# A change to a kernel

A Trainium2 kernel in raw Bass. Each change is traced through the code before it is run; then its result is given, and at the end why.

## The inputs

From the reference program:

~~~python
D_MODEL = 1024
BATCH = 1
SEQ = 512
DEPTH = 2
CHUNK = 64
REC_CHUNK = 16
Q_BLOCK = 128
N_MEM = 256
EPS = 1e-6
MASK_VALUE = -1e30
LB_FLOOR = 1e-30
MLA_HEADS = 4
MLA_Q_LORA = 256
MLA_KV_LORA = 256
MLA_NOPE = 128
MLA_ROPE = 64
MLA_V = 128
MLA_QK = MLA_NOPE + MLA_ROPE
ROPE_THETA = 10000.0
GLA_HEADS = 4
GLA_DK = 32
GLA_DV = 64
GLA_GATE_RANK = 16
GLA_TAU = 16.0
HGRN_HEADS = 4
HGRN_DK = 64
HGRN_DV = 64
D_MIX = MLA_HEADS * MLA_V + GLA_HEADS * GLA_DV + HGRN_HEADS * HGRN_DV
IN_SIZES = (
    MLA_Q_LORA, MLA_KV_LORA, MLA_ROPE,
    GLA_HEADS * GLA_DK, GLA_HEADS * GLA_DK, GLA_HEADS * GLA_DV,
    GLA_GATE_RANK, GLA_HEADS * GLA_DV,
    HGRN_HEADS * HGRN_DK, HGRN_HEADS * HGRN_DK,
    HGRN_HEADS * HGRN_DV, HGRN_HEADS * HGRN_DV,
)
P_IN = sum(IN_SIZES)
CA_HEADS = 4
CA_HEAD_DIM = 128
D_FF = 2816
CONV_WIDTH = 3
kernel_name = 'hybrid_mla_gla_hgrn2_memory_convglu'
~~~

The reference program's inputs, by name, type and shape:

~~~text
x: float32 [1, 512, 1024]
mem: float32 [1, 256, 1024]
positions: int32 [1, 512]
norm_mix: float32 [2, 1024]
w_in: float32 [2, 1024, 2384]
mla_q_lat_norm: float32 [2, 256]
w_q_up: float32 [2, 256, 768]
mla_kv_lat_norm: float32 [2, 256]
w_kv_up: float32 [2, 256, 1024]
mla_q_norm: float32 [2, 192]
mla_k_norm: float32 [2, 192]
gla_w_gate: float32 [2, 16, 128]
gla_b_gate: float32 [2, 128]
gla_out_norm: float32 [2, 64]
hgrn_lb_logits: float32 [2, 256]
hgrn_out_norm: float32 [2, 64]
w_mix_out: float32 [2, 1024, 1024]
norm_ca: float32 [2, 1024]
norm_mem: float32 [2, 1024]
w_ca_q: float32 [2, 1024, 512]
w_ca_kv: float32 [2, 1024, 1024]
ca_q_norm: float32 [2, 128]
ca_k_norm: float32 [2, 128]
w_ca_out: float32 [2, 512, 1024]
norm_ffn: float32 [2, 1024]
w_ffn_in: float32 [2, 1024, 5632]
ffn_conv_w: float32 [2, 3, 2816]
ffn_conv_b: float32 [2, 2816]
w_ffn_out: float32 [2, 2816, 1024]
~~~

## The kernel

This version passes the check below. Parts that the changes do not touch are left out, as marked.

~~~python
def build_trunk(nc, A, out):
    import concourse.bass as bass
    from concourse import mybir
    from contextlib import ExitStack
    import math
    import numpy as np
    f32, f32r, bf16 = mybir.dt.float32, mybir.dt.float32r, mybir.dt.bfloat16
    i32, u8 = mybir.dt.int32, mybir.dt.uint8
    ACT, ALU, AX = mybir.ActivationFunctionType, mybir.AluOpType, mybir.AxisListType
    P = 128
    DEPTH, D, P_IN = A["w_in"].shape
    SEQ = A["x"].shape[1]
    NM = A["mem"].shape[1]
    NT, KD, MT = SEQ // P, D // P, NM // P
    QL, KVL = A["w_q_up"].shape[1], A["w_kv_up"].shape[1]
    NH = 4
    NOPE = VD = P
    QK = A["w_q_up"].shape[2] // NH
    ROPE = QK - NOPE
    GDK, GDV = A["gla_w_gate"].shape[2] // NH, A["gla_out_norm"].shape[1]
    RANK = A["gla_w_gate"].shape[1]
# ... lines 22 to 40 left out
    ROPE_LR = ROPE + RANK
    rows_of, at = {}, 0
# ... lines 43 to 45 left out
        rows_of[name] = (at, n)
        at += n
    ROWS = at
# ... lines 49 to 54 left out
    slabs, slab_at = [], {}
    def slab(name, nk, cols, src):
        slab_at[name] = len(slabs)
# ... lines 58 to 107 left out
    def half_of(name, w, nk_all, half, k0=0):
        for n in range((nk_all + 1) // 2):
            nk = min(2, nk_all - 2 * n)
            slab((name, half, n), nk, HALF, cut(w, k0 + 2 * n, nk, half * HALF, HALF))
    for half in range(2):
# ... lines 113 to 127 left out
    for half in range(2):
# ... lines 129 to 133 left out
        for half in range(2):
            half_of(("ffo", g), A["w_ffn_out"], FCG, half, k0=g * FCG)
    NS = len(slabs)
    RAW, SPLIT, SLAB = 3, 3, 1024
    with ExitStack() as ctx:
# ... lines 139 to 144 left out
        ident = sb("ident", [P, P])
        ones = sb("ones", [P, P])
        LEVELS = (1, 2, 4, 8, 16, 32, 64)
# ... lines 148 to 159 left out
        w_gate = sb("w_gate", [ROPE_LR, NH * GDK])
# ... lines 161 to 164 left out
        gate_tmp = sb("gate_tmp", [P, SEQ])
# ... lines 166 to 169 left out
        base = nc.sbuf_base - ARENA
        def place(name, kb, shape, dt=f32):
            size = 4 * int(np.prod(shape[1:]))
            assert int(kb * KB) + size <= ARENA, name
            return nc.alloc_sbuf_tensor_at(name, shape, dt, offset=base + int(kb * KB))
        x_hi = place("x_hi", 0, [P, KD, SEQ], f32r)
        x_lo = place("x_lo", 16, [P, KD, SEQ], f32r)
        scores_h = place("scores_h", 24, [P, NT, NH, P])
        R0, R1, R2, R3, R4, R5 = 32, 48, 72, 80, 104, 125
# ... lines 179 to 185 left out
        lat = place("lat", R1, [P, 4, SEQ])
# ... lines 187 to 192 left out
        q_sq = place("q_sq", R1, [P, NT, NH * QK])
        k_sq = place("k_sq", R0 + 8, [P, NT, NH * NOPE])
        ya_hi, ya_lo = place("ya_hi", R3 + 4, [P, NH, SEQ], f32r), place("ya_lo", R3 + 12, [P, NH, SEQ], f32r)
        yb_hi, yb_lo = place("yb_hi", R1 + 8, [P, NH, SEQ], f32r), place("yb_lo", R1 + 16, [P, NH, SEQ], f32r)
# ... lines 197 to 199 left out
        o_tok = place("o_tok", R1, [P, NT, 512])
        k_hat = place("k_hat", R1 + 8, [P, 3, NT, P])
        state = place("state", R1 + 14, [P, NT - 1, 512])
        o_sq = place("o_sq", R1 + 20, [P, 2, 512])
        Q, K = place("Q", R4, [P, 3, SEQ]), place("K", R4 + 6, [P, 3, SEQ])
        decay = place("decay", R4 + 12, [P, 3, SEQ])
        decay_m = place("decay_m", R4 + 18, [P, 3, SEQ // 2])
        rope_lr = place("rope_lr", R4 + 18, [ROPE_LR, SEQ])
        bv_tok = place("bv_tok", R5, [P, NT, NH * GDV])
        ci_tok = place("ci_tok", R5 + 4, [P, NT, NH * HDV])
        sg_tok = place("sg_tok", R5 + 8, [P, NT, 512])
        mem_tok = place("mem_tok", R0, [P, MT, D])
        m_hi, m_lo = place("m_hi", R1, [P, KD, NM], f32r), place("m_lo", R1 + 8, [P, KD, NM], f32r)
        ckv_tok = place("ckv_tok", R2, [P, MT, D])
        ckv_sq = place("ckv_sq", R3, [P, MT, NH, P])
        ckT = place("ckT", R3 + 4, [P, NH, NM])
        cq_tok = place("cq_tok", R3 + 8, [P, NT, NH * P])
        cqT = place("cqT", R3 + 16, [P, NH, SEQ])
        cq_sq = place("cq_sq", R4, [P, NT, NH * P])
        cprobsT = [place(f"cprobsT{i}", R4 + 8 + 10 * i, [P, MT, SEQ]) for i in range(2)]
# ... lines 220 to 222 left out
        gate_in = [place(f"gate_in{i}", 76 + 2.25 * i, [P, CONV - 1 + SEQ]) for i in range(2)]
        conv = [place(f"conv{i}", 81 + 2 * i, [P, SEQ]) for i in range(2)]
        conv_silu = [place(f"conv_silu{i}", 85 + 2 * i, [P, SEQ]) for i in range(2)]
        up_s = [place(f"up_s{i}", 89 + 2 * i, [P, SEQ]) for i in range(2)]
        act = [place(f"act{i}", 93 + 2 * i, [P, SEQ]) for i in range(2)]
        mix_rows, rows = place("mix_rows", R4 + 17, [KD, DEPTH, P]), place("rows", R4 + 20, [P, DEPTH, P])
        junk = place("junk", R5 + 8, [P, D], bf16)
        junk_v = place("junk_v", R5 + 4, [P, NH, QK], bf16)
        lb_rows = place("lb_rows", R4 + 0, [DEPTH * 2, P])
        lb_t = place("lb_t", R4 + 1, [P, 8, 2, DEPTH])
        pos_i = place("pos_i", R4 + 2, [P, NT], i32)
        pos_f = place("pos_f", R4 + 3, [P, NT])
        ang = place("ang", R4 + 4, [P, NT, ROPE // 2])
        turns_i = place("turns_i", R4 + 5, [P, NT, ROPE // 2], i32)
        turns = place("turns", R4 + 6, [P, NT, ROPE // 2])
        over = place("over", R4 + 7, [P, NT, ROPE // 2])
        freq = place("freq", R4 + 8, [P, ROPE // 2])
        pairs = place("pairs", R4 + 9, [P, len(LEVELS), P // 2])
        pb = [ctx.enter_context(nc.psum_tensor(f"bank{i}", [P, 512], f32)) for i in range(8)]
        names = """lo_split hi_split slab_used spread_in mem_in rows_t gains_ready chain_v chain_a chain_p
            hT_mm h_in h_sq_done h_sq_sum r_cols_mm hk_mm hk_evac x_hi_done x_lo_done r_done r_diag_done r_mm r_bc_done
            lat_mm lat_evac lat_sq_done lat_sq_sum lat_hi_done lat_lo_done lat_ss_mm r_lat_done
            rope_mm rope_lr_done rope_t rope_evac q_mm q_evac k_mm k_evac v_mm v_evac qk_ss qk_r qk_done qkT_mm qkT_evac
            feat_mm feat_evac f_sig q_silu tok_mm tok_evac gate_mm gate_exp gate_min gate_done
            score_mm score_max score_exp probs_done probsT_mm probsT_evac pv_mm pv_hi pv_lo
            qk_prod diag_mm diag_evac decays_done scores_base q_level k_level sweep_mm swept khat_t khat_evac u_mm state_done o_mm o_sq_done o_evac o_ss o_r o_done yT_mm yT_hi yT_lo
            proj_mm h_added mem_r memT_mm m_hi_done m_lo_done ckv_mm ckv_evac ck_ss ck_r ck_done ckT_mm ckT_evac
# ... lines 250 to 252 left out
        S = {n: ctx.enter_context(nc.semaphore(n)) for n in names}
# ... lines 254 to 256 left out
        def gain_of(layer, name, n):
            c = rows_of[name][0] + n
            return gains_all[:, layer, c:c + 1]
# ... lines 260 to 268 left out
            def link(ins):
                count[0] += 1
                ins.then_inc(sem, 1)
                eng.wait_ge(sem, count[0])
# ... lines 273 to 296 left out
        PER_LAYER = dict(
# ... lines 298 to 300 left out
            gate_mm=1, diag_mm=1, score_mm=20, probsT_mm=20, pv_mm=2 * NH, sweep_mm=4 * len(LEVELS), khat_t=3, u_mm=NT - 1,
# ... lines 302 to 311 left out
        def past(layer, name):
            return layer * PER_LAYER[name]
        with nc.Block() as block:
            arrivals, total = [], [0] * RAW
            @block.sync
            def _(sp):
                def x_tile(t):
                    sp.dma_start(x_tok[:, t, :], A["x"][0, t * P:(t + 1) * P, :]).then_inc(x_in[t], 16)
                def small_rows():
                    for name, (r0, n) in rows_of.items():
# ... lines 322 to 326 left out
                        sp.dma_start(rows[r0 - KD:r0 - KD + n, :, :], src).then_inc(S["rows_in"], 16)
# ... lines 328 to 332 left out
                for layer in range(DEPTH):
                    for i, (nk, cols, src) in enumerate(slabs):
                        gi = layer * NS + i
                        if i == slab_at["q_up", 0]:
                            sp.dma_start(w_gate[ROPE:ROPE_LR, :], A["gla_w_gate"][layer]).then_inc(S["spread_in"], 16)
# ... lines 338 to 340 left out
                        if i == slab_at["mix", 1, 0]:
# ... lines 342 to 345 left out
                            for m in range(MT):
                                sp.dma_start(mem_tok[:, m, :], A["mem"][0, m * P:(m + 1) * P, :]).then_inc(S["mem_in"], 16)
# ... lines 348 to 356 left out
                for half in range(2):
                    for t in range(NT):
                        sp.wait_ge(S["h_added"], DEPTH * PER_LAYER["h_added"] - NT * (2 - half) + t + 1)
# ... lines 360 to 459 left out
            released = {}
            freed, count = {}, {}
            @block.tensor
            def _(pe):
                def turn_rows(src, n):
                    for l in range(DEPTH):
                        mm = pe.transpose(pb[6][:, l * P:l * P + n], src[0:n, l, :], ident[0:n, 0:n])
                    mm.then_inc(S["rows_t"], 1)
                pe.wait_ge(S["identity_done"], 1)
                pe.wait_ge(S["logits_in"], 16)
                pe.transpose(pb[7][:, 0:2 * DEPTH], lb_rows[:, :], ident[0:2 * DEPTH, 0:2 * DEPTH]).then_inc(S["lbT"], 1)
                freed[7] = (S["bounds_done"], 1)
                freed[6] = (S["gains_ready"], 1)
                for layer in range(DEPTH):
                    def mark(ins, sem):
                        ins.then_inc(sem, 1)
                        count[id(sem)] = count.get(id(sem), 0) + 1
                        return sem, count[id(sem)]
                    def claim(b):
                        if b in freed:
                            pe.wait_ge(*freed[b])
                    def use(name):
                        nk, cols, _ = slabs[slab_at[name]]
                        i = layer * NS + slab_at[name]
                        pe.wait_ge(S["lo_split"], i + 1)
                        return [w[i % SPLIT][:, 0:nk * cols].rearrange("p (k c) -> p k c", k=nk) for w in (w_hi, w_lo)]
                    def product(o, a, b, first, last):
                        (ah, al), (bh, bl) = a, b
                        pe.matmul(o, ah, bh, start=first, stop=False)
                        pe.matmul(o, ah, bl, start=False, stop=False)
                        return pe.matmul(o, al, bh, start=False, stop=last)
# ... lines 491 to 510 left out
                    def turn_x_first():
                        for t in range(NT):
                            turn_x(0, t, 7)
                        freed[7] = (S["h_in"], KD)
                    def spread_r(n):
                        claim(4)
                        if layer == 0 and n == 0:
                            pe.wait_ge(S["r_diag_done"], 1)
                            src = r_diag[:, :, :].rearrange("p t c -> p (t c)")
                        else:
                            pe.wait_ge(S["h_sq_sum"], past(layer, "h_sq_sum") + 2 * n)
                            src = h_sq[:, 0, :]
                        mark(pe.matmul(pb[4][:, :], ones[:, :], src, start=True, stop=True), S["r_mm"])
                        freed[4] = (S["r_bc_done"], past(layer, "r_bc_done") + n + 1)
                    def r_columns(n):
                        claim(6)
                        pe.wait_ge(S["h_sq_sum"], past(layer, "h_sq_sum") + n)
                        for t in range(NT):
                            mm = pe.matmul(pb[6][:, t:t + 1], h_sq[:, 0, t * P:(t + 1) * P], ones[:, 0:1], start=True, stop=True)
                        mark(mm, S["r_cols_mm"])
                        freed[6] = (S["r_done"], past(layer, "r_done") + n + 1)
                    def turn_back(ts):
                        for t in ts:
                            for half in range(2):
                                b = 4 + 2 * (t % 2) + half
                                claim(b)
                                for c in range(NT):
                                    mm = pe.transpose(pb[b][:, c * P:(c + 1) * P], h[:, half * NT + c, t * P:(t + 1) * P], ident[:, :])
                                mark(mm, S["hk_mm"])
                                freed[b] = (S["hk_evac"], 2 * t + half + 1)
                    def feature_chunk(name, b, w, done, evac, cols=P):
                        claim(b)
                        wh, wl = use(name)
                        for k in range(KD):
                            pe.wait_ge(S["x_lo_done"], past(layer, "x_lo_done") + w * KD + k + 1)
                            mm = product(pb[b][0:cols, :], (wh[:, k, :], wl[:, k, :]), (x_hi[:, k, :], x_lo[:, k, :]),
# ... lines 547 to 552 stand in the diff
                        for i, n in enumerate(names):
                            if i in before:
                                before[i]()
                            wh, wl = use(n)
                            for kk in range(slabs[slab_at[n]][0]):
                                if ready is not None:
                                    pe.wait_ge(*ready(k))
                                (xh, xl), kx = (x, k0 + k) if x2 is None or k < k2 else (x2, k - k2)
                                for t in range(nt):
                                    if k == 0 and not opened:
                                        claim(b0 + t)
                                    c = slice(t * P, (t + 1) * P)
                                    a, b = ((wh[:, kk, c], wl[:, kk, c]), (xh[:, kx, :], xl[:, kx, :])) if turned else \
                                        ((xh[:, kx, c], xl[:, kx, c]), (wh[:, kk, :], wl[:, kk, :]))
                                    mm = product(pb[b0 + t][:, 0:cols], a, b, k == 0 and not opened, k == nk_all - 1)
# ... lines 568 to 573 left out
                    def attend(base, banks, groups, score, n_keys, q_from, values, pT, pr, steps=None, between=lambda i: None):
# ... lines 575 to 577 left out
                        for i in steps or range(items + pv_after(base)):
# ... lines 579 to 589 left out
                            if 0 <= j < items:
# ... lines 591 to 593 left out
                                for c in range(0, sum(n_keys(t) for t in groups[j % n_groups]), P):
                                    mm = pe.transpose(pb[b][:, c:c + P], pr[j % FLIGHT][:, c:c + P], ident[:, :])
                                mark(mm, S["probsT_mm"])
                                freed[b] = (S["probsT_evac"], past(layer, "probsT_evac") + base + j + 1)
                            j = i - pv_after(base)
                            if 0 <= j < items and j % n_groups == n_groups - 1:
                                hd = j // n_groups
                                b = pv_banks[hd % len(pv_banks)]
                                claim(b)
# ... lines 603 to 607 left out
                                                   start=(n == 0), stop=(n == n_blocks - 1))
                                mark(mm, S["pv_mm"])
                                freed[b] = (S["pv_lo"], past(layer, "pv_lo") + base // MLA_ITEMS * NH + hd + 1)
# ... lines 611 to 631 stand in the diff
                    pe.wait_ge(S["lat_sq_sum"], past(layer, "lat_sq_sum") + 2)
                    for n in range(2):
                        for t in range(NT):
                            mm = pe.matmul(pb[1][:, n * NT + t:n * NT + t + 1], lat_sq[:, 2 * n, t * P:(t + 1) * P],
                                           ones[:, 0:1], start=True, stop=True)
                    mark(mm, S["lat_ss_mm"])
                    freed[1] = (S["r_lat_done"], past(layer, "r_lat_done") + 1)
                    claim(6)
                    pe.wait_ge(S["rope_lr_done"], past(layer, "rope_lr_done") + 1)
                    for t in range(NT):
                        mm = pe.transpose(pb[6][:, t * ROPE:(t + 1) * ROPE], rope_lr[0:ROPE, t * P:(t + 1) * P], ident[0:ROPE, 0:ROPE])
                    mark(mm, S["rope_t"])
                    freed[6] = (S["rope_evac"], past(layer, "rope_evac") + 1)
# ... lines 645 to 647 left out
                                    S["q_mm"], (S["q_evac"], past(layer, "q_evac") + NT * n))
                    token_group([("kv_up", 0)], 0, NH * P, L, 2, lambda k: (S["lat_lo_done"], past(layer, "lat_lo_done") + k + 3), S["k_mm"], (S["k_evac"], past(layer, "k_evac") + 0))
                    token_group([("kv_up", 1)], 4, NH * P, L, 2, None, S["v_mm"], (S["v_evac"], past(layer, "v_evac") + 0))
# ... lines 651 to 660 stand in the diff
                            pe.wait_ge(S["qk_done"], past(layer, "qk_done") + z * NT + t + 1)
                            b = 2 * (t % 2)
                            claim(b)
                            for hd in range(NH):
                                mm = pe.transpose(pb[b][:, hd * P:(hd + 1) * P], src[:, t, PAIR * (hd // 2) + P * (hd % 2):][:, 0:P], ident[:, :])
                            mark(mm, S["qkT_mm"])
                            freed[b] = (S["qkT_evac"], past(layer, "qkT_evac") + 2 * (z * NT + t) + 1)
                            claim(b + 1)
                            for r in range(2):
                                mm = pe.transpose(pb[b + 1][:, r * P:(r + 1) * P], src[:, t, PAIR * r + 2 * NOPE:PAIR * (r + 1)], ident[:, :])
                            mark(mm, S["qkT_mm"])
                            freed[b + 1] = (S["qkT_evac"], past(layer, "qkT_evac") + 2 * (z * NT + t) + 2)
                    def tok_unit(name, group, k, ts):
                        wh, wl = use((name, k // 2))
# ... lines 675 to 716 left out
                    def mix_units(where):
                        for u in range(mixed[0], mixed[0] + MIX_UNITS[where]):
                            k, c = u // NT, u % NT
                            wh, wl = use(("mix", 0, k // 2))
# ... lines 721 to 771 left out
                    for n in range(NT):
# ... lines 773 to 789 left out
                        mark(mm, S["o_mm"])
                        freed[b] = (S["o_evac"], past(layer, "o_evac") + n + 1)
                    mix_units("o")
                    for c in range(4):
                        claim(c)
                        for n in range(NT):
                            pe.wait_ge(S["o_done"], past(layer, "o_done") + n + 1)
# ... lines 797 to 818 stand in the diff
                    memory_half(0)
                    token_group([("caq", n) for n in range(KD // 2)], 0, NH * P, X, 0, lambda k: (S["x_lo_done"], past(layer, "x_lo_done") + KD + k + 1),
                                S["cq_mm"], (S["cq_evac"], past(layer, "cq_evac") + 0), before={2: lambda: r_columns(1)})
                    def queries_turned():
                        for t in range(NT):
                            claim(4 + t)
                            pe.wait_ge(S["cq_evac"], past(layer, "cq_evac") + t + 1)
                            for hd in range(NH):
                                mm = pe.transpose(pb[4 + t][:, hd * P:(hd + 1) * P], cq_tok[:, t, hd * P:(hd + 1) * P], ident[:, :])
                            mark(mm, S["cqT_mm"])
                            freed[4 + t] = (S["cqT_evac"], past(layer, "cqT_evac") + t + 1)
                    def keys_turned():
                        pe.wait_ge(S["ck_done"], past(layer, "ck_done") + 1)
                        for r in range(2):
                            claim(2 + r)
# ... lines 834 to 844 left out
                    def steps(*some):
# ... lines 846 to 848 left out
                        attend(MLA_ITEMS, CA_BANKS, CA_GROUPS, ca_score, lambda t: NM, lambda n: 0,
                               lambda n, hd: ckv_tok[:, n, HALF + hd * P:HALF + (hd + 1) * P], cprobsT, cprobs, some)
                    memory_half(1, before={1: operands_turned, 2: lambda: steps(0, 1), 3: lambda: steps(2)})
                    steps(*range(3, NH * len(CA_GROUPS) + pv_after(MLA_ITEMS)))
                    project("cao", NH, lambda k: (S["pv_lo"], past(layer, "pv_lo") + NH + k + 1), X, H_ADDS, 0, k0=NH)
                    project("cao", NH, None, X, H_ADDS, 1, k0=NH)
                    for g in range(FG):
# ... lines 856 to 865 stand in the diff
                            project(("ffo", g), FCG, lambda k: (S["a_lo_done"], past(layer, "a_lo_done") + g * FCG + k + 1), (a_hi, a_lo),
                                    (2 + g) * H_ADDS, half, turned=layer < DEPTH - 1)
            @block.scalar
            def _(act_):
# ... lines 870 to 879 left out
                def gains_in(r0, r1, n):
                    act_.wait_ge(S["rows_t"], n)
                    act_.activation(gains_all[:, :, r0:r1], pb[6][:, 0:DEPTH * P].rearrange("p (l r) -> p l r", l=DEPTH)[:, :, 0:r1 - r0],
                                    ACT.Copy).then_inc(S["gains_ready"], 1)
                    act_.wait_ge(S["gains_ready"], n)
                gains_in(0, KD, 1)
                act_.wait_ge(S["constants_made"], 1)
                for layer in range(DEPTH):
                    def split_through(i):
                        while nsplit[0] <= min(i, DEPTH * NS - 1):
                            k = nsplit[0]
                            n = slabs[k % NS][0] * slabs[k % NS][1]
                            act_.wait_ge(raw_in[k % RAW], arrivals[k])
                            if k >= SPLIT:
                                act_.wait_ge(*released[k - SPLIT])
                            act_.activation(w_hi[k % SPLIT][:, 0:n], raw[k % RAW][:, 0:n], ACT.Copy).then_inc(S["hi_split"], 1)
                            nsplit[0] += 1
                    def ahead(name):
                        split_through(layer * NS + slab_at[name] + SPLIT - 1)
                    def inverse_rms(dst, tmp, ss, n, done):
                        link(act_.activation(tmp, ss, ACT.Ln, bias=eps_c[:, 0:1], scale=1.0 / n))
                        act_.activation(dst, tmp, ACT.Exp, scale=-0.5).then_inc(done, 1)
                    LOG_EXP = "natural_log_exp_and_others"
                    def norm(w, name, ks):
                        for k in ks:
# ... lines 905 to 912 stand in the diff
                        act_.wait_ge(S["r_cols_mm"], past(layer, "r_cols_mm") + n)
                        inverse_rms(small[:, r_col + 8:r_col + 12], small[:, r_col + 4:r_col + 8], pb[6][:, 0:NT], D, S["r_done"])
                    def r_of_rows(n):
                        act_.wait_ge(S["r_mm"], past(layer, "r_mm") + n + 1)
                        inverse_rms(r_bc[:, :], r_bc[:, :], pb[4][:, :], D, S["r_bc_done"])
                    def attend(base, banks, groups, n_keys, scale, pT, pr, y, turns_first, between):
                        score_banks, turn_banks, pv_banks = banks
                        n_groups = len(groups)
                        items = NH * n_groups
                        def exponentials(i):
# ... lines 923 to 926 left out
                            for t in groups[i % n_groups]:
                                n, st = n_keys(t), ATT + base // MLA_ITEMS * NH * NT + hd * NT + t
                                ex = act_.activation(pr[i % FLIGHT][:, c:c + n], pb[score_banks[i % len(score_banks)]][:, c:c + n], ACT.Exp,
                                                     bias=small[:, st + 32:st + 33], scale=scale(hd, t),
# ... lines 931 to 933 left out
                        def turned(j):
# ... lines 935 to 964 left out
                    if layer == 0:
                        split_through(0)
                        for k in range(KD):
                            act_.wait_ge(S["hT_mm"], k + 1)
                            act_.activation(x_hi[:, k, :], pb[k][:, :], ACT.Copy, scale=gain_of(0, "norm_mix", k)).then_inc(S["x_hi_done"], 1)
                        split_through(1)
                        for k in range(1, KD):
                            act_.wait_ge(S["x_lo_done"], k + 1)
# ... lines 973 to 991 left out
                    for n in range(4):
                        ahead(("lat", n))
                        act_.wait_ge(S["lat_evac"], past(layer, "lat_evac") + n + 1)
                        act_.activation(lat_sq[:, n, :], lat[:, n, :], ACT.Square).then_inc(S["lat_sq_done"], 1)
                        g_ = gain_of(layer, "mla_q_lat_norm", n) if n < 2 else gain_of(layer, "mla_kv_lat_norm", n - 2)
                        act_.activation(lat_hi[:, n, :], lat[:, n, :], ACT.Copy, scale=g_).then_inc(S["lat_hi_done"], 1)
# ... lines 998 to 1031 left out
                    for t in range(NT):
                        c = R_QK + 4 * t
                        act_.wait_ge(S["qk_ss"], past(layer, "qk_ss") + t + 1)
                        link(act_.activation(small[:, c + 96:c + 100], small[:, c + 64:c + 68], ACT.Ln, bias=eps_c[:, 2:3]))
                        act_.activation(small[:, c + 128:c + 132], small[:, c + 96:c + 100], ACT.Exp, scale=-0.5).then_inc(S["qk_r"], 1)
                    for t in range(NT):
# ... lines 1038 to 1044 stand in the diff
                        act_.wait_ge(S["qk_ss"], past(layer, "qk_ss") + NT + t + 1)
                        inverse_rms(small[:, c + 128:c + 132], small[:, c + 96:c + 100], small[:, c + 64:c + 68], QK, S["qk_r"])
                    ahead(("bvr", 0))
                    act_.wait_ge(S["gate_min"], past(layer, "gate_min") + 1)
                    act_.activation(decay[:, 0, :], decay[:, 0, :], ACT.Exp, scale=1.0 / TAU).then_inc(S["gate_done"], 1)
                    def qkT(z, ts):
                        dn, dr = ((qT_n, qT_r), (kT_n, kT_r))[z]
                        for t in ts:
                            b = 2 * (t % 2)
                            act_.wait_ge(S["qkT_mm"], past(layer, "qkT_mm") + 2 * (z * NT + t) + 1)
                            act_.activation(dn[:, :, t * P:(t + 1) * P], pb[b][:, :].rearrange("p (h q) -> p h q", h=NH),
                                            ACT.Copy, scale=gain_of(layer, "mla_qk_nope", 0) if z else 1.0).then_inc(S["qkT_evac"], 1)
# ... lines 1057 to 1069 left out
                    act_.activation(decay[:, 1:3, :], decay[:, 1:3, :], ACT.Sigmoid).then_inc(S["f_sig"], 1)
# ... lines 1071 to 1138 left out
                    act_.wait_ge(S["mem_in"], past(layer, "mem_in") + 16 * MT)
# ... lines 1140 to 1146 left out
                    for k in range(KD):
                        act_.wait_ge(S["memT_mm"], past(layer, "memT_mm") + k // 2 + 1)
                        act_.activation(m_hi[:, k, :], pb[4 + k // 2][:, (k % 2) * NM:(k % 2 + 1) * NM], ACT.Copy,
                                        scale=gain_of(layer, "norm_mem", k)).then_inc(S["m_hi_done"], 1)
# ... lines 1151 to 1153 left out
                    def memory_half(half):
                        for m in range(MT):
                            act_.wait_ge(S["ckv_mm"], past(layer, "ckv_mm") + MT * half + m + 1)
# ... lines 1157 to 1171 left out
                    for r in range(2):
                        act_.wait_ge(S["ckT_mm"], past(layer, "ckT_mm") + r + 1)
                        act_.activation(ckT[:, 2 * r:2 * r + 2, :], pb[2 + r][:, :].rearrange("p (h q) -> p h q", h=2), ACT.Copy,
                                        scale=gain_of(layer, "ca_k_norm", 0)).then_inc(S["ckT_evac"], 1)
                    ahead(("ckv", 1, 1))
                    for t in range(NT):
                        act_.wait_ge(S["cqT_mm"], past(layer, "cqT_mm") + t + 1)
                        act_.activation(cqT[:, :, t * P:(t + 1) * P], pb[4 + t][:, :].rearrange("p (h q) -> p h q", h=NH),
                                        ACT.Copy, scale=gain_of(layer, "ca_q_norm", 0)).then_inc(S["cqT_evac"], 1)
# ... lines 1181 to 1197 left out
                    for g in range(FG):
                        for c in range(FCG):
                            n = g * FCG + c
                            ahead(("gate", g, c))
                            ahead(("up", g, c))
# ... lines 1203 to 1211 left out
                            act_.wait_ge(S["act_ready"], past(layer, "act_ready") + n + 1)
                            act_.activation(a_hi[:, c, :], act[n % 2][:, :], ACT.Copy).then_inc(S["a_hi_done"], 1)
                        if g == FG - 1 and layer + 1 < DEPTH:
                            act_.preload_act_table_set(LOG_EXP)
# ... lines 1216 to 1221 stand in the diff
            @block.vector
            def _(dve):
                link = chain(dve, S["chain_v"])
                link(dve.memset(ones[:, :], 1.0))
                inv = (np.float32(THETA) ** (-np.arange(0, ROPE, 2, dtype=np.float32) / np.float32(ROPE))).astype(np.float32)
                for j in range(ROPE // 2 - 1):
                    dve.memset(freq[:, j:j + 1], float(inv[j]))
                link(dve.memset(freq[:, ROPE // 2 - 1:ROPE // 2], float(inv[-1])))
# ... lines 1230 to 1267 left out
                for layer in range(DEPTH):
                    def low_half(w, name, k):
                        dve.wait_ge(S["x_hi_done"], past(layer, "x_hi_done") + w * KD + k + 1)
                        dve.scalar_tensor_tensor(x_lo[:, k, :], h[:, k, :], gain_of(layer + w // 3, name, k), x_hi[:, k, :].bitcast(f32),
                                                 ALU.mult, ALU.subtract).then_inc(S["x_lo_done"], 1)
                    def h_squares(w, half):
# ... lines 1274 to 1276 left out
                        if half:
                            link(dve.tensor_tensor(h_sq[:, 0:2, :], h_sq[:, 0:2, :], h_sq[:, c:c + 2, :], ALU.add))
                            dve.tensor_tensor(h_sq[:, 0, :], h_sq[:, 0, :], h_sq[:, 1, :], ALU.add).then_inc(S["h_sq_sum"], 1)
# ... lines 1280 to 1326 left out
                    def add_to_h(base, half, between=lambda c: None):
                        if base == 0 and layer == 0:
                            dve.wait_ge(S["h_in"], KD)
                        for c in range(NT):
                            k = half * NT + c
                            dve.wait_ge(S["proj_mm"], past(layer, "proj_mm") + base + k + 1)
                            dve.tensor_tensor(h[:, k, :], h[:, k, :], pb[PROJ_BANKS[base // H_ADDS][half] + c][:, :], ALU.add).then_inc(S["h_added"], 1)
                            between(c)
# ... lines 1335 to 1338 left out
                    def add_to_tokens(base):
                        dve.wait_ge(S["hk_evac"], 2 * NT)
                        for half in range(2):
                            for t in range(NT):
                                dve.wait_ge(S["proj_mm"], past(layer, "proj_mm") + base + half * NT + t + 1)
                                c = slice(half * HALF, (half + 1) * HALF)
                                dve.tensor_tensor(h_tok[:, t, c], h_tok[:, t, c], pb[PROJ_BANKS[base // H_ADDS][half] + t][:, :], ALU.add
                                                  ).then_inc(S["h_added"], 1)
# ... lines 1347 to 1349 left out
                    if layer == 0:
                        dve.wait_ge(S["gains_ready"], 1)
                        dve.wait_ge(S["identity_done"], 1)
                        for k in range(KD):
                            dve.wait_ge(S["x_hi_done"], k + 1)
                            dve.scalar_tensor_tensor(x_lo[:, k, :], pb[k][:, :], gain_of(0, "norm_mix", k), x_hi[:, k, :].bitcast(f32),
                                                     ALU.mult, ALU.subtract).then_inc(S["x_lo_done"], 1)
# ... lines 1357 to 1365 left out
                    if layer == 0:
                        dve.wait_ge(S["gains_ready"], 2)
# ... lines 1368 to 1375 left out
                    for n in range(4):
                        dve.wait_ge(S["lat_mm"], past(layer, "lat_mm") + n + 1)
                        dve.tensor_tensor(lat[:, n, :], pb[n][:, :], r_bc[:, :], ALU.mult).then_inc(S["lat_evac"], 1)
                        if n == 1:
                            dve.wait_ge(S["rope_mm"], past(layer, "rope_mm") + 1)
                            dve.tensor_tensor(rope_lr[:, :], pb[5][0:ROPE_LR, :], r_bc[0:ROPE_LR, :], ALU.mult
                                              ).then_inc(S["rope_lr_done"], 1)
# ... lines 1383 to 1396 left out
                    def query(t):
# ... lines 1398 to 1403 left out
                        rope = rope_of(q_tok, t)
# ... lines 1405 to 1410 left out
                    def shared_rope_key():
# ... lines 1412 to 1418 left out
                        dve.tensor_reduce(small[:, R_KR:R_KR + NT], sq, AX.X, ALU.add).then_inc(S["kr_done"], 1)
# ... lines 1420 to 1426 left out
                    def key(t):
                        nope, rope = nope_of(k_tok, t), rope_of(k_tok, t)
# ... lines 1429 to 1431 left out
                        dve.tensor_tensor(rope, kr_rot[:, t, :].unsqueeze(1).unsqueeze(1).to_broadcast([P, 2, 2, ROPE]),
                                          factor.to_broadcast([P, 2, 2, ROPE]), ALU.mult).then_inc(S["qk_done"], 1)
                    dests = [decay[:, 1, :], decay[:, 2, :], Q[:, 1, :], Q[:, 2, :], Q[:, 0, :], K[:, 0, :]]
# ... lines 1435 to 1445 left out
                    for t in range(NT):
                        feature(t + 1)
                        key_squares(t)
# ... lines 1449 to 1455 stand in the diff
                    dve.wait_ge(S["f_sig"], past(layer, "f_sig") + 1)
                    for n in range(2):
                        r, fl = lb_rest[:, n:n + 1], lb_floor[:, n:n + 1]
                        dve.tensor_scalar(K[:, 1 + n, :], K[:, 1 + n, :], r, None, ALU.mult)
                        link(dve.tensor_scalar(decay[:, 1 + n, :], decay[:, 1 + n, :], r, fl, ALU.mult, ALU.add))
                        dve.tensor_scalar(decay[:, 1 + n, :], decay[:, 1 + n, :], 1.0, None, ALU.min)
# ... lines 1462 to 1464 left out
                    def next_queries(x, m):
                        f = slice(1, 3) if x else slice(0, 1)
                        if m == 0:
                            ins = dve.tensor_tensor(Q[:, f, :], Q[:, f, :], decay[:, f, :], ALU.mult)
                        else:
                            q = odd_blocks(Q[:, f, :], m)
                            d = block_decay(m, slice(0, P), f).rearrange("p f (b two) -> p f b two", two=2)[:, :, :, 0:1]
                            ins = dve.tensor_tensor(q, q, d.to_broadcast([P, 1 + x, SEQ // (2 * m), m]), ALU.mult)
# ... lines 1473 to 1501 left out
                    for n in range(NT - 1):
                        dve.wait_ge(S["u_mm"], past(layer, "u_mm") + n + 1)
                        for hh in range(2 * NH):
# ... lines 1505 to 1509 left out
                            else:
                                st = dve.scalar_tensor_tensor(state[r, n, c], state[r, n - 1, c], block_decay(P, r, f)[:, n:n + 1],
# ... lines 1512 to 1530 left out
                        gated(n)
                    for c in range(4):
                        dve.wait_ge(S["yT_hi"], past(layer, "yT_hi") + c + 1)
# ... lines 1534 to 1544 stand in the diff
                    keys = ckv_tok[:, :, 0:HALF].rearrange("p m (h x) -> p m h x", h=NH)
                    key_r = small[:, R_CK + 16:R_CK + 24].rearrange("p (m h) -> p m h", m=MT).unsqueeze(3)
                    dve.wait_ge(S["ckv_evac"], past(layer, "ckv_evac") + MT)
                    link(dve.tensor_tensor(ckv_sq[:, :, :, :], keys, keys, ALU.mult))
                    dve.tensor_reduce(small[:, R_CK:R_CK + 8].rearrange("p (m h) -> p m h", m=MT), ckv_sq[:, :, :, :], AX.X, ALU.add
                                      ).then_inc(S["ck_ss"], 1)
                    dve.wait_ge(S["ck_r"], past(layer, "ck_r") + 1)
                    dve.tensor_tensor(keys, keys, key_r.to_broadcast([P, MT, NH, P]), ALU.mult).then_inc(S["ck_done"], 1)
# ... lines 1553 to 1567 left out
                    for g in range(FG):
                        for c in range(FCG):
# ... lines 1570 to 1573 left out
                            dve.wait_ge(S["ffn_mm"], past(layer, "ffn_mm") + 2 * n + 1)
                            dve.tensor_tensor(gi[:, CONV - 1:], pb[4 * g + 2 * (n % 2)][:, :], r_bc[:, :], ALU.mult).then_inc(S["gate_ready"], 1)
                            dve.wait_ge(S["gate_ready"], past(layer, "gate_ready") + n + 1)
# ... lines 1577 to 1581 left out
                            dve.wait_ge(S["ffn_mm"], past(layer, "ffn_mm") + 2 * n + 2)
                            link(dve.tensor_tensor(up_s[n % 2][:, :], pb[4 * g + 2 * (n % 2) + 1][:, :], r_bc[:, :], ALU.mult))
                            dve.wait_ge(S["silu_done"], past(layer, "silu_done") + 2 * n + 2)
                            dve.tensor_tensor(act[n % 2][:, :], conv_silu[n % 2][:, :], up_s[n % 2][:, :], ALU.mult).then_inc(S["act_ready"], 1)
# ... lines 1586 to 1615 left out
~~~

## The check

Each version is built for the chip and then run in the instruction-level simulator with its race detector on. The run must end, and the outputs must be finite and agree with the reference within bounds. A version can fail by a data race, a semaphore race, a deadlock, NaN or inf, wrong values, a read of memory that it has not written, or a refusal by the build. The simulator fills memory that was never written with NaN and refuses most reads of bytes that still belong to an earlier tile. The race detector takes semaphore waits and drains, with what follows from them, as order. Queue order serves between TensorE's matmuls and transposes, except in the row-tile case below; on another engine it does not order a compute instruction's write after an earlier compute instruction's read, whatever the distance. It also counts as data races, when nothing orders them, two engines on one PSUM bank and 32-partition quadrant, reads included; two matmuls from different row tiles of one tiling mode into one bank and quadrant; and two Pool instructions in which different Q7 cores both read or both write the same 16 partitions, the cores being counted from each operand's start partition. A wait on an engine's compute instruction covers its earlier compute instructions. Most reads of SBUF or PSUM bytes last written under another tensor's name are refused, padding included.

## Change 1, to the kernel above

~~~diff
--- before.py
+++ after.py
@@ -547,6 +547,18 @@
                                          k == 0, k == KD - 1)
                         released[layer * NS + slab_at[name]] = mark(mm, done)
                         freed[b] = evac
+                    def chunk_pair(names, banks, w, dones, evacs):
+                        for ks in (range(KD // 2), range(KD // 2, KD)):
+                            for name, b, done, evac in zip(names, banks, dones, evacs):
+                                if ks[0] == 0:
+                                    claim(b)
+                                wh, wl = use(name)
+                                for k in ks:
+                                    pe.wait_ge(S["x_lo_done"], past(layer, "x_lo_done") + w * KD + k + 1)
+                                    mm = product(pb[b][:, :], (wh[:, k, :], wl[:, k, :]), (x_hi[:, k, :], x_lo[:, k, :]), k == 0, k == KD - 1)
+                                if ks[-1] == KD - 1:
+                                    released[layer * NS + slab_at[name]] = mark(mm, done)
+                                    freed[b] = evac
                     def token_group(names, b0, cols, x, k0, ready, done, evac, nt=NT, before={}, x2=None, k2=None, opened=False, turned=False):
                         nk_all = sum(slabs[slab_at[n]][0] for n in names)
                         k = 0
@@ -611,21 +623,24 @@
                             between(i)
                     if layer == 0:
                         transpose_x()
-                    for n in range(4):
-                        feature_chunk(("lat", n), n, 0, S["lat_mm"], (S["lat_evac"], past(layer, "lat_evac") + n + 1))
-                        if n == 1:
-                            if layer == 0:
-                                claim(6)
-                                pe.wait_ge(S["rows_in"], 16 * (len(rows_of) - 2))
-                                turn_rows(rows, ROWS - KD)
-                                freed[6] = (S["gains_ready"], 2)
-                                turn_x_first()
-                            else:
-                                r_columns(0)
-                                spread_r(0)
-                            feature_chunk("rope", 5, 0, S["rope_mm"], (S["rope_lr_done"], past(layer, "rope_lr_done") + 1), ROPE_LR)
-                            if layer == 0:
-                                spread_r(0)
+                    def lat_evac(n):
+                        return (S["lat_evac"], past(layer, "lat_evac") + n + 1)
+                    if layer == 0:
+                        for n in range(2):
+                            feature_chunk(("lat", n), n, 0, S["lat_mm"], lat_evac(n))
+                        claim(6)
+                        pe.wait_ge(S["rows_in"], 16 * (len(rows_of) - 2))
+                        turn_rows(rows, ROWS - KD)
+                        freed[6] = (S["gains_ready"], 2)
+                        turn_x_first()
+                    else:
+                        chunk_pair([("lat", n) for n in range(2)], (0, 1), 0, [S["lat_mm"]] * 2, [lat_evac(n) for n in range(2)])
+                    feature_chunk("rope", 5, 0, S["rope_mm"], (S["rope_lr_done"], past(layer, "rope_lr_done") + 1), ROPE_LR)
+                    if layer:
+                        r_columns(0)
+                    spread_r(0)
+                    for n in range(2, 4):
+                        feature_chunk(("lat", n), n, 0, S["lat_mm"], lat_evac(n))
                     X = (x_hi, x_lo)
                     feature_chunk(("feat", 0), 0, 0, S["feat_mm"], (S["feat_evac"], past(layer, "feat_evac") + 1))
                     claim(1)
@@ -651,10 +666,10 @@
                     for n in range(1, len(FEATS)):
                         feature_chunk(("feat", n), n % 4, 0, S["feat_mm"], (S["feat_evac"], past(layer, "feat_evac") + n + 1))
                         if n == 2:
-                            claim(4)
+                            claim(7)
                             pe.wait_ge(S["spread_in"], past(layer, "spread_in") + 16 * (1 + len(spread_of)))
-                            mark(pe.matmul(pb[4][:, :], w_gate[ROPE:ROPE_LR, :], rope_lr[ROPE:ROPE_LR, :], start=True, stop=True), S["gate_mm"])
-                            freed[4] = (S["gate_min"], past(layer, "gate_min") + 1)
+                            mark(pe.matmul(pb[7][:, :], w_gate[ROPE:ROPE_LR, :], rope_lr[ROPE:ROPE_LR, :], start=True, stop=True), S["gate_mm"])
+                            freed[7] = (S["gate_min"], past(layer, "gate_min") + 1)
                     def transpose_qk(z, ts):
                         src = (q_tok, k_tok)[z]
                         for t in ts:
@@ -797,22 +812,23 @@
                             mm = pe.transpose(pb[c][:, n * P:(n + 1) * P], o_tok[:, n, c * P:(c + 1) * P], ident[:, :])
                         mark(mm, S["yT_mm"])
                         freed[c] = (S["yT_lo"], past(layer, "yT_lo") + c + 1)
-                    def project(name, nk, ready, x, base, half, k0=0, x2=None, k2=None, turned=True):
+                    def project(name, nk, ready, x, base, half, k0=0, before={}, x2=None, k2=None, turned=True):
                         token_group([(name, half, n) for n in range((nk + 1) // 2)], PROJ_BANKS[base // H_ADDS][half], HALF, x, k0, ready,
-                                    S["proj_mm"], (S["h_added"], past(layer, "h_added") + base + NT * half), x2=x2, k2=k2, turned=turned)
+                                    S["proj_mm"], (S["h_added"], past(layer, "h_added") + base + NT * half), before=before, x2=x2, k2=k2, turned=turned)
                     YA, YB = (ya_hi, ya_lo), (yb_hi, yb_lo)
                     token_group([("mix", 0, n) for n in range(2, 4)], 4, HALF, YB, 0, lambda k: (S["yT_lo"], past(layer, "yT_lo") + k + 1),
                                 S["proj_mm"], (S["h_added"], past(layer, "h_added")), opened=True, turned=True)
-                    project("mix", KD, None, YA, 0, 1, x2=YB, k2=NH)
-                    pe.wait_ge(S["mem_in"], past(layer, "mem_in") + 16 * MT)
-                    for c in range(KD // 2):
-                        claim(4 + c)
-                        for k in range(2):
-                            for m in range(MT):
-                                mm = pe.transpose(pb[4 + c][:, k * NM + m * P:k * NM + (m + 1) * P],
-                                                  mem_tok[:, m, (2 * c + k) * P:(2 * c + k + 1) * P], ident[:, :])
-                        mark(mm, S["memT_mm"])
-                        freed[4 + c] = (S["m_lo_done"], past(layer, "m_lo_done") + 2 * c + 2)
+                    def memory_turned():
+                        pe.wait_ge(S["mem_in"], past(layer, "mem_in") + 16 * MT)
+                        for c in range(KD // 2):
+                            claim(4 + c)
+                            for k in range(2):
+                                for m in range(MT):
+                                    mm = pe.transpose(pb[4 + c][:, k * NM + m * P:k * NM + (m + 1) * P],
+                                                      mem_tok[:, m, (2 * c + k) * P:(2 * c + k + 1) * P], ident[:, :])
+                            mark(mm, S["memT_mm"])
+                            freed[4 + c] = (S["m_lo_done"], past(layer, "m_lo_done") + 2 * c + 2)
+                    project("mix", KD, None, YA, 0, 1, before={3: memory_turned}, x2=YB, k2=NH)
                     def memory_half(half, before={}):
                         token_group([("ckv", half, n) for n in range(KD // 2)], 4 - 4 * half, HALF, (m_hi, m_lo), 0,
                                     lambda k: (S["m_lo_done"], past(layer, "m_lo_done") + k + 1), S["ckv_mm"], (S["ckv_evac"], past(layer, "ckv_evac") + MT * half), nt=MT, before=before)
@@ -856,10 +872,14 @@
                         for c in range(FCG):
                             n = g * FCG + c
                             b = 4 * g + 2 * (n % 2)
-                            feature_chunk(("gate", g, c), b, 2, S["ffn_mm"], (S["gate_ready"], past(layer, "gate_ready") + n + 1))
-                            feature_chunk(("up", g, c), b + 1, 2, S["ffn_mm"], (S["act_ready"], past(layer, "act_ready") + n + 1))
+                            evacs = [(S[e], past(layer, e) + n + 1) for e in ("gate_ready", "act_ready")]
                             if n == 0:
+                                chunk_pair([("gate", g, c), ("up", g, c)], (b, b + 1), 2, [S["ffn_mm"]] * 2, evacs)
+                                continue
+                            feature_chunk(("gate", g, c), b, 2, S["ffn_mm"], evacs[0])
+                            if n == 1:
                                 spread_r(1)
+                            feature_chunk(("up", g, c), b + 1, 2, S["ffn_mm"], evacs[1])
                             if layer == DEPTH - 1 and n in (1, 3):
                                 turn_back((n - 1, n))
                         for half in range(2):
@@ -905,8 +925,6 @@
                             act_.wait_ge(S["h_added"], past(layer, "h_added") + (w - 1 if w < 3 else 3) * H_ADDS + k + 1)
                             act_.activation(x_hi[:, k, :], h[:, k, :], ACT.Copy,
                                             scale=gain_of(layer + w // 3, name, k)).then_inc(S["x_hi_done"], 1)
-                        if w == 3 and ks[-1] == KD - 1:
-                            split_through((layer + 1) * NS + 1)
                         for k in ks:
                             act_.activation(h_sq[:, k, :], h[:, k, :], ACT.Square).then_inc(S["h_sq_done"], 1)
                     def r_of_columns(n, r_col):
@@ -1038,7 +1056,7 @@
                         ahead(("feat", t + 2))
                         if t == 2:
                             act_.wait_ge(S["gate_mm"], past(layer, "gate_mm") + 1)
-                            link(act_.activation(gate_tmp[:, :], pb[4][:, :], ACT.Abs, bias=gain_of(layer, "gla_b_gate", 0)))
+                            link(act_.activation(gate_tmp[:, :], pb[7][:, :], ACT.Abs, bias=gain_of(layer, "gla_b_gate", 0)))
                             link(act_.activation(gate_tmp[:, :], gate_tmp[:, :], ACT.Exp, scale=-1.0))
                             act_.activation(gate_tmp[:, :], gate_tmp[:, :], ACT.Ln, bias=ones[:, 0:1]).then_inc(S["gate_exp"], 1)
                         c = R_QK + 4 * (NT + t)
@@ -1216,6 +1234,7 @@
                             ahead((("ffo", g), 1, 3))
                             norm(3, "norm_mix", range(KD // 2))
                             ahead((("ffo", g), 1, FCG // 2 - 1))
+                            split_through((layer + 1) * NS + 1)
                             norm(3, "norm_mix", range(KD // 2, KD))
                         else:
                             ahead((("ffo", g), 1, FCG // 2))
@@ -1449,7 +1468,7 @@
                         if t:
                             key(t - 1)
                     dve.wait_ge(S["gate_exp"], past(layer, "gate_exp") + 1)
-                    link(dve.tensor_scalar(decay[:, 0, :], pb[4][:, :], gain_of(layer, "gla_b_gate", 0), 0.0, ALU.add, ALU.min))
+                    link(dve.tensor_scalar(decay[:, 0, :], pb[7][:, :], gain_of(layer, "gla_b_gate", 0), 0.0, ALU.add, ALU.min))
                     dve.tensor_tensor(decay[:, 0, :], decay[:, 0, :], gate_tmp[:, :], ALU.subtract).then_inc(S["gate_min"], 1)
                     key(NT - 1)
                     feature(len(FEATS) - 1)
@@ -1534,11 +1553,11 @@
                         dve.tensor_tensor(yb_lo[:, c, :], pb[c][:, :], yb_hi[:, c, :].bitcast(f32), ALU.subtract
                                           ).then_inc(S["yT_lo"], 1)
                     add_with_norm(0, 0, 1, "norm_ca")
-                    add_to_h(0, 1)
                     for k in range(KD):
                         dve.wait_ge(S["m_hi_done"], past(layer, "m_hi_done") + k // 2 * 2 + 2)
                         dve.scalar_tensor_tensor(m_lo[:, k, :], pb[4 + k // 2][:, (k % 2) * NM:(k % 2 + 1) * NM], gain_of(layer, "norm_mem", k),
                                                  m_hi[:, k, :].bitcast(f32), ALU.mult, ALU.subtract).then_inc(S["m_lo_done"], 1)
+                    add_to_h(0, 1)
                     for k in range(KD // 2, KD):
                         low_half(1, "norm_ca", k)
                     h_squares(1, 1)
~~~

### Trace

1. Hunks in order.
- `chunk_pair` is new. It uses two slabs in alternation and touches `x_lo_done`, two banks, `released` and `freed`.
- Lat/rope: layer 1 pairs lat 0 and 1 on banks 0 and 1. Rope (bank 5) now precedes `r_columns(0)` (bank 6) and `spread_r(0)` (bank 4).
- The gate product moves from bank 4 to bank 7 on PE, ACT and DVE.
- `project` gains `before`. `memory_turned` (banks 4 to 7, `memT_mm`) runs at index 3 of the mix half 1 group.
- FFN: gate 0 and up 0 are paired, and `spread_r(1)` now follows gate 1.
- ACT: `split_through((layer + 1) * NS + 1)` moves before the second half of `norm(3, ...)`.
- DVE: the `m_lo` loop moves before `add_to_h(0, 1)`.

2. `chunk_pair`, first trips. ks = 0..3 runs lat 0 into bank 0 with start at k=0, then lat 1 into bank 1. ks = 4..7 finishes lat 0 and marks `lat_mm`, then finishes lat 1 and marks again. The marks keep their old order, so lat 0 is count 1 of the layer and lat 1 is count 2. The two open accumulation groups lie in different banks, so neither group's first matmul clears the other's bits. Two slabs are held out of SPLIT = 3, and splitting slab 1 of the layer does not need slab 0 released. The FFN pair marks gate and then up, which matches the DVE waits `2 * n + 1` and `2 * n + 2`. The helper closes.

3. Does the moved split block? FCG appears to be 11, which gives six ffo slabs per half, 0 to 5. `ahead((("ffo", g), 1, FCG // 2 - 1))` splits through slab 4 plus 2, which is slab 0 of the next layer. The moved call splits slab 1 of the next layer and waits for the release of slab 4. PE consumes slab 4 from `a_hi` and `a_lo`, without the new `x_hi`. No cycle shows, and lat 1 is split before `x_hi` 4..7, which suits the pair.

4. Does rope before `r_columns(0)` close a cycle in layer 1? Rope appears to be the third slab. The printed splits before layer 1 reach only the second. `ahead(("lat", 0))` reaches the third, but the ACT reads of `r_cols_mm` and `r_mm` that precede it are in the lines left out (973 to 991). If ACT waits there before splitting rope, PE and ACT wait on each other. The printed lines do not decide this.

5. Gate in bank 7. `token_group([("kv_up", 1)], 4, ...)` used banks 4 to 7, with `v_evac` as its release. `claim(7)` therefore waits for the last bank's evacuation. Both readers, the ACT `Abs` and the DVE `tensor_scalar`, now name `pb[7]`. DVE reads after `gate_exp`, so the two do not share the bank at one time. `freed[7]` is set to `gate_min`, which covers both reads. Bank 7 closes, subject to the unseen placement of the v evacuations.

6. `spread_r(1)` after gate 1. Gate 1 goes to bank 2 and the spread to bank 4, while group g=0 uses banks 0 to 3, so the banks are disjoint. ACT must have split gate 1, apparently the third slab of the FFN, before it waits for `r_mm`. That order is in left-out lines and stays open like step 4.

7. `memory_turned`, bank side. `project("mix", KD, ...)` has four names, n = 0..3, of two k each. Slabs 0 to 2 cover k = 0..5, then `before[3]` runs, then slab 3 covers k = 6 and 7. The claims on banks 4 to 7 wait for the `h_added` counts of half 0, which `add_with_norm(0, 0, ...)` supplies before the `m_lo` loop. `mem_in` comes from SP at `mix, 1, 0`. SP still has the later mix slabs behind that point, so its wait cannot need them. No deadlock on this side.

8. Does DVE hang, with `m_lo` now before `add_to_h(0, 1)`? `m_lo` waits for `m_hi_done`, and the printed ACT loop for that needs only `memT_mm`. If ACT took the second norm half before `m_hi`, there would be a cycle. The old DVE order, `m_lo` before `low_half(1, ...)` for k 4..7, fits the norm coming after. The left-out lines hold that order.

9. What does PE read after `memory_turned`? At k = 6, `(x2, k - k2)` with `k2=NH` = 4 gives YB, kx = 2. At k = 7, kx = 3. So slab 3 reads `yb_hi[:, 2:4, :]` and `yb_lo[:, 2:4, :]` for t = 0..3.

10. Who writes those bytes? `yb_hi` is placed at `R1 + 8` = 56 KiB, with [P, 4, 512] fp32 = 8 KiB, so it covers 56 to 64. Its blocks 2 and 3 cover 60 to 64. `m_lo` is placed at `R1 + 8` = 56 KiB, with [P, 8, 256] = 8 KiB, so it also covers 56 to 64. Each k of `m_lo` is 1 KiB, so k = 4..7 covers 60 to 64, exactly the blocks that slab 3 still reads. `m_hi` covers 48 to 56 and misses YB. `yb_lo` covers 64 to 72 and is untouched.

11. Is the write ordered after the read? DVE waits `m_hi_done` at `k // 2 * 2 + 2`. For k = 4 that is count 6, from the ACT activation after `memT_mm` count 3. The marks of `memT_mm` are on transposes issued before slab 3's matmuls. A wait on them covers earlier PE work, such as k = 4 and 5 on `yb_hi` blocks 0 and 1, but not k = 6 and 7. Previously the transposes followed the whole projection, so the same wait covered every YB read, and `add_to_h(0, 1)` had also waited on `proj_mm` first. Both orders are gone.

12. Could another chain restore the order? The printed DVE loop has no `proj_mm` wait. On ACT, only a split waiting for the release of slab `mix, 1, 3` before the `m_hi` loop would do it. `ahead(("mix", 1, 3))` waits only for the release of slab 2 of that half, since it reaches two slabs on with SPLIT = 3. A further-ahead split in lines 1140 to 1146 is not shown. `claim(4 + c)` holds PE, not DVE. The Trainium skill describes the engines as independent processors that synchronise only through semaphores, so the longer issue path on DVE gives no order.

13. Weighing. The firmest finding is the unordered DVE write of `m_lo[:, 4:8, :]` against the PE reads of `yb_hi[:, 2:4, :]`, already in layer 0. In time it could also show as a read of bytes under another tensor's name, but the missing order is what a race detector reports. The possible ACT/PE cycles of steps 4 and 6 rest on unseen lines and rank below it. The forecast is a data race.

Verdict before the run: it fails with a data race (chance of passing: 14 in 100).

### Result

The version read memory that it had not written, or went out of bounds.

~~~text
RuntimeError: Attempt to read data for sbuf tensor yb_hi_74 (id: 62) accessed memory that's potentially conflicting with
  - m_lo_96 (line 174, 
~~~

## Trying a fix

Steps 10 and 11 found this: `yb_hi_74` (id 62) is the tensor refused and `m_lo_96` (line 174, cut there) its overwriter. The fourth k of `m_lo` onwards needs a wait on the projection's eighth `proj_mm`; that keeps the interleaving and the arena layout.

~~~diff
--- before.py
+++ after.py
@@ -1555,4 +1555,6 @@
                     add_with_norm(0, 0, 1, "norm_ca")
                     for k in range(KD):
+                        if k == KD // 2:
+                            dve.wait_ge(S["proj_mm"], past(layer, "proj_mm") + 2 * NT)
                         dve.wait_ge(S["m_hi_done"], past(layer, "m_hi_done") + k // 2 * 2 + 2)
                         dve.scalar_tensor_tensor(m_lo[:, k, :], pb[4 + k // 2][:, (k % 2) * NM:(k % 2 + 1) * NM], gain_of(layer, "norm_mem", k),
~~~

Count `2 * NT` is the last mark of mix half 1, so every read of `yb_hi` blocks 2 and 3 precedes `m_lo[:, 4:8, :]`. Blocks 0 and 1 are already covered through `memT_mm`. PE's last mix slab needs no `m_lo`, so the wait should add no cycle. What remains is the risk of steps 4 and 6, ACT waits in left-out lines that the first fault may have hidden. A pass is likelier than not. Chance of passing: 73 in 100.

The patched version passed the check.

The patch cures the fault: the new wait orders `m_lo[:, 4:8, :]` after the last matmuls that read `yb_hi`, and the run shows neither the refusal nor a deadlock, though the patched version was not run on a chip. "The fourth k" in the cause is wrong: `KD // 2` is k = 4, the fifth. That count `2 * NT` marks the end of the last slab rests on left-out lines 568 to 573, where `proj_mm` is marked, and is inferred from the waits of `add_to_h`. Given up is the overlap of those four `m_lo` writes, and of the `add_to_h(0, 1)` adds behind them, with the last mix slab. No run tested the other hunks alone.

## Why change 1 failed

The deciding rule is the check's: most reads of SBUF or PSUM bytes last written under another tensor's name are refused, and this matmul read of `yb_hi` was. Before the change, the transposes after the whole projection and the `proj_mm` waits of `add_to_h(0, 1)` kept `m_lo` off those bytes until PE had read them. A chip is exposed too: the Trainium skill's overview says that engines synchronise only through semaphores, so matmuls could take `m_lo` values. That is not run.

The trace in hindsight. Step 13 went wrong in "The forecast is a data race", and the verdict repeats it. Steps 9 to 12 had the right buffers, blocks and missing wait, but the choice of symptom was assumed. Step 13 mentioned the refused read only to set it aside.

The printed code favoured it. After the transposes PE still had 2 k times 4 tiles times 3 matmuls, 24 in all, each over 512 columns. Once `add_with_norm(0, 0, 1, "norm_ca")` was done, only `m_hi_done` held the `m_lo` writes, and the message shows that one landed before a read of `yb_hi`.

The possible ACT/PE cycles of steps 4 and 6 did not occur in the simulator: the patched version keeps those lines and ran to the end.

To carry over. When work is hoisted ahead of reads that it used to follow, such as the last slab of a group, compare the byte range of everything it triggers with the operands still to be read. If a differently named tensor can be written there before the read, weigh the refused read alongside the data race.
